# A change to a kernel

A Trainium2 kernel in raw Bass. Each change is traced through the code before it is run; then its result is given, and at the end why.

## The inputs

From the reference program:

~~~python
D_MODEL = 2048
BATCH = 1
SEQ = 512
DEPTH = 2
CHUNK = 64
N_MEM = 256
N_A_LAYERS = DEPTH // 2
N_B_LAYERS = DEPTH - N_A_LAYERS
D_RNN = 3 * D_MODEL // 4
RNN_BLOCK = 128
N_RNN_BLOCKS = D_RNN // RNN_BLOCK
CONV_WIDTH = 4
LRU_C = 8.0
SB_HEAD_DIM = 128
D_SB = 3 * D_MODEL // 4
N_SB_HEADS = D_SB // SB_HEAD_DIM
N_MEM_HEADS = 4
MEM_HEAD_DIM = 128
D_MEM = N_MEM_HEADS * MEM_HEAD_DIM
D_MIX = D_RNN + D_MEM
Q_BLOCK = 128
EPS = 1e-6
kernel_name = "yoco_rglru_stickbreaking_memory_trunk"
_drawn_inputs = setup_inputs
def setup_inputs(seed: int = 0) -> dict:
    key = jax.random.key(seed)
    ks = jax.random.split(key, 24)
    f32 = jnp.float32
    def normal(k, shape, scale):
        return jax.random.normal(k, shape, f32) * scale
    def gain(k, shape):
        return 1.0 + 0.02 * jax.random.normal(k, shape, f32)
    a_pow = jax.random.uniform(ks[13], (N_A_LAYERS, D_RNN), f32, 0.9, 0.999)
    s = a_pow ** (1.0 / LRU_C)
    lru_lambda = jnp.log(s) - jnp.log1p(-s)
    return {
        "x": normal(ks[0], (BATCH, SEQ, D_MODEL), 1.0),
        "mem": normal(ks[1], (BATCH, N_MEM, D_MODEL), 1.0),
        "mem_norm": gain(ks[2], (D_MODEL,)),
        "w_mem_kv": normal(ks[3], (DEPTH, D_MODEL, 2 * D_MEM), D_MODEL ** -0.5),
        "norm_a": gain(ks[4], (N_A_LAYERS, D_MODEL)),
        "w_in_a": normal(ks[5], (N_A_LAYERS, D_MODEL, 2 * D_RNN + 2 * D_MEM), D_MODEL ** -0.5),
        "conv_w": normal(ks[6], (N_A_LAYERS, CONV_WIDTH, D_RNN), CONV_WIDTH ** -0.5),
        "conv_b": normal(ks[7], (N_A_LAYERS, D_RNN), 0.01),
        "w_rec_gate": normal(ks[8], (N_A_LAYERS, N_RNN_BLOCKS, RNN_BLOCK, RNN_BLOCK), RNN_BLOCK ** -0.5),
        "b_rec_gate": normal(ks[9], (N_A_LAYERS, D_RNN), 0.01),
        "w_in_gate": normal(ks[10], (N_A_LAYERS, N_RNN_BLOCKS, RNN_BLOCK, RNN_BLOCK), RNN_BLOCK ** -0.5),
        "b_in_gate": normal(ks[11], (N_A_LAYERS, D_RNN), 0.01),
        "lru_lambda": lru_lambda,
        "w_out_a": normal(ks[12], (N_A_LAYERS, D_MIX, D_MODEL), D_MIX ** -0.5),
        "kv_norm": gain(ks[14], (D_MODEL,)),
        "w_kv": normal(ks[15], (D_MODEL, 2 * D_SB), D_MODEL ** -0.5),
        "norm_b": gain(ks[16], (N_B_LAYERS, D_MODEL)),
        "w_in_b": normal(ks[17], (N_B_LAYERS, D_MODEL, 2 * D_SB + 2 * D_MEM), D_MODEL ** -0.5),
        "w_out_b": normal(ks[18], (N_B_LAYERS, D_SB + D_MEM, D_MODEL), (D_SB + D_MEM) ** -0.5),
        "final_norm": gain(ks[19], (D_MODEL,)),
    }
def setup_inputs(seed=0):
    import zlib
    import numpy as np
    out = dict(_drawn_inputs(seed))
    spreads = {}
    factors = {'mem_norm': 8.0,
     'norm_a': 6.601,
     'b_rec_gate': 8.0,
     'b_in_gate': 8.0,
     'kv_norm': 8.0,
     'norm_b': 8.0,
     'final_norm': 2.916}
    for name, (base, spread) in spreads.items():
        noise = np.random.default_rng([zlib.crc32(name.encode()), seed]).standard_normal(out[name].shape)
        drawn = base * np.exp(spread * noise) if base else spread * noise
        out[name] = __import__('jax').numpy.asarray(drawn.astype(out[name].dtype))
    for name, factor in factors.items():
        out[name] = (out[name] * factor).astype(out[name].dtype)
    return out
~~~

## The kernel

This version passes the check below. Parts that the changes do not touch are left out, as marked.

~~~python
from contextlib import ExitStack
import concourse.bass as bass
from concourse import mybir
P = 128
T = 512
D = 2048
NK = D // P
KS = 4
C = 512
NT = T // P
M = 256
NMB = M // P
# ... lines 13 to 29 left out
KQ = NK // 2
# ... lines 31 to 33 left out
VC = DR // 2
# ... lines 35 to 37 left out
F_MEM, F_X = 0, 4
# ... lines 39 to 52 left out
        self.eng, self.sem, self.base, self.n = eng, sem, 0, 0
# ... lines 54 to 59 left out
    def link(self, ins):
        self.wait(self.mark(ins))
# ... lines 62 to 64 left out
    def leave(self, turns):
        assert self.n == self.per, self.n
        self.base, self.n = self.total + turns * self.per, 0
def trunk(nc, x, x_t, mem, mem_t, gain_cols, chan_cols, w_mem_kv, w_in_a, w_rec_gate, w_in_gate,
          w_out_a, w_kv, w_in_b, w_out_b, final_norm, out):
# ... lines 70 to 76 stand in the diff
    y2_dram = nc.dram_tensor("y2_scratch", [NK, P, T], F32, kind="Internal").ap()
    h_dram = nc.dram_tensor("h_scratch", [T, D], F32, kind="Internal").ap()
    h_v = h_dram.rearrange("(t p) n -> p t n", p=P)
    sums_dram = nc.dram_tensor("weight_sums", [4, 4, KQ * P, C], F32, kind="Internal").ap()
    def weights(s, n):
        w = (woa, wob)[s]
        b11, b12, b21, b22 = (w[KQ * P * r:KQ * P * (r + 1), C * (2 * n + c):C * (2 * n + c + 1)]
                              for r in range(2) for c in range(2))
        return (b11, b12, b21, b22, *(sums_dram[2 * s + n, m] for m in range(4)))
    ht_dram = nc.dram_tensor("ht_scratch", [NK, P, T], F32, kind="Internal").ap()
    v_sums = nc.dram_tensor("value_sums", [KQ * P, 4 * VC], F32, kind="Internal").ap()
    def value_weights(n):
# ... lines 89 to 92 left out
        at = VC * ("p5", "p7", "p4", "p6").index(name)
        return v_sums[k:k + P, at:at + VC]
    kv_dram = nc.dram_tensor("kv_scratch", [NB, P, 4, T], F32, kind="Internal").ap()
    with ExitStack() as ctx:
        def sb(name, shape, dt=F32):
            return ctx.enter_context(nc.sbuf_tensor(name, shape, dt))
        def sem(name):
            return ctx.enter_context(nc.semaphore(name))
        act_hi = sb("act_hi", [P, NK, T], F32R)
        act_lo = sb("act_lo", [P, NK, T], F32R)
        w_hi = sb("w_hi", [P, 2, KS, C], F32R)
        w_lo = sb("w_lo", [P, 2, KS, C], F32R)
# ... lines 105 to 110 stand in the diff
        vm = sb("vm", [P, 2, NMB, MH * P])
        XR = 4 * (T + 4)
        work_at = nc.sbuf_base
        work = sb("work", [P, XR + 8 * 2048])
        assert nc.sbuf_base - work_at >= 4 * (XR + 8 * 2048) and f_at + 4 * 4096 <= work_at
# ... lines 116 to 120 left out
        def split_at(name, shape, n, offset=0):
            at = f_at if n is None else work_at + 4 * (XR + 2048 * n)
            return nc.alloc_sbuf_tensor_at(name, shape, F32R, offset=at + 4 * offset)
# ... lines 124 to 156 left out
        def h_rows(q, t, k):
            c, second = H_UNITS[q]
            at = P * (2 * second + k)
# ... lines 160 to 185 left out
        def quad(rows, k=KQ):
# ... lines 187 to 197 left out
        ident = sb("ident", [P, P])
        ones = sb("ones", [P, P])
# ... lines 200 to 207 left out
        g_mem, g_a, g_kv, g_b = (gains[:, 16 * n:16 * n + 16] for n in range(4))
# ... lines 209 to 219 left out
        rinv = sb("rinv", [P, 4])
        main = ctx.enter_context(nc.psum_tensor("main", [P, 4, C], F32))
        aux = ctx.enter_context(nc.psum_tensor("aux", [P, 4, C], F32))
        def v_psum(i):
# ... lines 224 to 231 stand in the diff
        sumsq_ready = sem("sumsq_ready")
        hi_ready = sem("hi_ready")
        lo_ready = sem("lo_ready")
        slab_done = sem("slab_done")
# ... lines 236 to 263 left out
        fill_hi = sem("fill_hi")
        fill_lo = sem("fill_lo")
        const_ready = sem("const_ready")
        const_step = sem("const_step")
# ... lines 268 to 338 left out
        def _(sp):
            extra = [0]
            def load_slab(G, j, src, rows=None):
                if not (isinstance(G, int) and 4 * G + j < 2):
                    sp.wait_ge(lo_ready, 4 * (4 * G + j - 1 + extra[0]))
# ... lines 344 to 353 stand in the diff
                        load_slab(G, j, w[:, bass.ds(col, C)])
                for j in range(4):
                    if G0 == G_B and j < 2:
                        sp.wait_ge(v_lo, (V_TILES - 2, V_TILES)[j])
                    load_slab(G0, j, w[:, 0:C])
                    if G0 == G_A and j == 0:
                        load_fill(F_X + 3, x_tv[3])
                    if G0 == G_A and j < 2:
                        sp.dma_start(x_nat[:, 2 + j, :], x_v[:, 2 + j, :]).then_inc(nat_loaded[2], 16)
                with sp.Fori(0, NPAIR - 1) as i:
                    group(2 * i + (G0 + 1), C * i + DR)
                    group(2 * i + (G0 + 2), C * i + C)
# ... lines 366 to 379 stand in the diff
                        sp.dma_start(chan[:], chan_cols).then_inc(chan_loaded, 16)
                    if 4 * m + j in (3, 4):
                        t = 4 * m + j - 3
                        sp.dma_start(mem_nat[:, t, :], mem_v[:, t, :]).then_inc(nat_loaded[0], 16)
                    if m in (1, 2) and j == 2:
                        load_fill(F_X + m - 1, x_tv[m - 1])
                    if m == 3 and j == 0:
                        load_fill(F_X + 2, x_tv[2])
                    if m == 3 and j in (1, 3):
                        sp.dma_start(x_nat[:, j // 2, :], x_v[:, j // 2, :]).then_inc(nat_loaded[1], 16)
            load_in(wa, G_A)
            def load_proj(s, u):
# ... lines 392 to 397 left out
                if u < 5 or u >= 8:
                    sp.wait_ge(lo_ready, 4 * (U_PROJ[s] + u - (1 if u < 6 else 3)))
                sp.dma_start(proj_raw[RAW[u]], w[C * c:C * (c + 1), :].rearrange("(k p) n -> p k n", p=P)
                             ).then_inc(proj_loaded[RAW[u]], 16)
            def load_quad(y, dst, k0, k, tok, loaded):
                sp.dma_start(dst, y[k0:k0 + k, :, tok:tok + HALF].rearrange("k p t -> p k t")).then_inc(loaded, 16)
            def load_out(s, y):
                sp.wait_ge(y_stored, 64 * s + 32)
                if s == 0:
                    sp.wait_ge(fill_lo, 4 * (F_X + 4))
# ... lines 408 to 411 left out
                sp.wait_ge(y_stored, 64 * s + 48)
                sp.wait_ge(mkv_lo, 4 * s + 4)
                load_quad(y, q_12[s][0], KQ, 4, 0, q12_loaded[0])
                load_quad(y, q_22[s][0], KQ, 4, HALF, q22_loaded[0])
                sp.wait_ge(sums_made[2 * s], 16 * 32)
                load_proj(s, 2)
                sp.wait_ge(a_lo, 20 * s + 4)
# ... lines 419 to 422 left out
                sp.wait_ge(y_stored, 64 * s + 64)
# ... lines 424 to 427 left out
                sp.wait_ge(sums_made[2 * s + 1], 16 * 32)
                for u in range(14, N_PROJ):
                    load_proj(s, u)
                    if u == 15:
                        sp.wait_ge(sum_ready, 6 * s + 6)
# ... lines 433 to 435 left out
            def load_value(n):
                if n in (1, 2):
                    sp.wait_ge(lo_ready, 4 * (4 * (G_KV + 2) + 3 + extra[0]))
                elif n in (3, 4, 5):
                    sp.wait_ge(lo_ready, 4 * (4 * (G_KV + 2) + 4 + extra[0]))
                elif n:
                    sp.wait_ge(v_lo, n - 4)
                if n == 3 * KQ:
                    for m in range(2):
                        sp.wait_ge(ts_stored[m], 8 * KQ)
                sp.dma_start(v_raw[v_slot(n)], value_weights(n)).then_inc(v_loaded[v_slot(n)], 16)
            for i in range(12):
                load_slab(G_KV + i // 4, i % 4, w_kv[:, C * (i // 4):C * (i // 4) + C])
# ... lines 449 to 452 left out
            for t in range(NT):
                for half in range(2):
                    sp.wait_ge(scaled[half], t + 1)
                    sp.dma_start(out_v[:, t, 1024 * half:1024 * half + 1024],
                                 h2[:, t, 2 * half:2 * half + 2].rearrange("p c n -> p (c n)")).then_inc(out_stored, 16)
# ... lines 458 to 467 stand in the diff
                                    pattern=[[-1, P]], channel_multiplier=1).then_inc(const_ready, 1)
            nc.gpsimd.affine_select(out=m_keep[:], in_=m_keep[:], compare_op=ALU.is_ge, fill=0.0, base=0,
                                    pattern=[[1, P]], channel_multiplier=-1).then_inc(const_ready, 1)
            nc.gpsimd.affine_select(out=m_beta[:], in_=m_beta[:], compare_op=ALU.is_gt, fill=0.0, base=0,
                                    pattern=[[-1, P]], channel_multiplier=1).then_inc(const_ready, 1)
            def move(n, dst, src, op):
                for r in range(4):
                    rows = slice(2 * P * r, 2 * P * r + 2 * P)
                    pool.dma_start(dst[rows], src[rows], accum_op=op).then_inc(sums_made[n], 16)
# ... lines 477 to 492 left out
            def store_value(m):
                pool.wait_ge(vo_lo, 2 * m + 2)
                for r in range(2):
                    for t in range(2):
                        at = P * (2 * (m // 2) + t)
# ... lines 498 to 500 left out
            pool.wait_ge(sumsq_ready, NMB + NT)
# ... lines 502 to 530 left out
        def _(act):
            extra = [0]
            def split(G, j, gain=None):
                if not (isinstance(G, int) and 4 * G + j < 2):
                    act.wait_ge(slab_done, 4 * G + j - 1 + extra[0])
                act.wait_ge(w_loaded[j % 2], 16 * (2 * G + j // 2 + 1))
# ... lines 537 to 550 left out
            def h_fill(q):
# ... lines 552 to 561 left out
                nc.scalar.activation(raw, banks, ACT.Copy).then_inc(h_raw, 1)
                act.wait_ge(h_raw, q + 1)
                act.wait_ge(slab_done, U_PROJ[0] + (20 if q < 4 else N_PROJ))
                for k in range(2):
                    kk = ks.start + k
                    nc.scalar.activation(act_hi[:, kk, :], raw[:, k, :], ACT.Copy, scale=g_kv[:, kk:kk + 1]
                                         ).then_inc(h_hi, 1)
            def fill_t(f, c, dst, width, freed=None):
# ... lines 570 to 577 stand in the diff
                                                accum_out=ss[:, t, c:c + 1])
                last.then_inc(sumsq_ready, 1)
            def proj_split(s, u):
                act.wait_ge(slab_done, U_PROJ[s] + u - 1)
                act.wait_ge(proj_loaded[RAW[u]], 16 * raw_loads(s, u))
                for k in (0, 2):
                    nc.scalar.activation(w_hi[:, u % 2, k:k + 2, :], proj_raw[RAW[u]][:, k:k + 2, :], ACT.Copy
                                         ).then_inc(hi_ready, 2)
            def y_split(src, slot, h):
                ks, tok = place(slot, h)
                nc.scalar.activation(act_hi[:, ks, tok], src, ACT.Copy).then_inc(a_hi, 1)
            def y_quad(src, slot):
                for h in range(2):
                    y_split(src[:, 4 * h:4 * h + 4, :], slot, h)
            def root(n, k=4):
                act.wait_ge(ms_ready, n)
                nc.scalar.activation(rms[:, 0:k], ms[:, 0:k], ACT.Sqrt).then_inc(rms_ready, 1)
            def keys_out(L):
                act.wait_ge(kmt_done, L + 1)
                for n in range(2):
# ... lines 598 to 615 stand in the diff
                        if j:
                            fill_t(F_MEM + j, j, memt_hi, M)
                            split(0, j, g_mem)
                        if j == 3:
                            split(1, 0, g_mem)
                            act.wait_ge(lam_in, 1)
                            nc.scalar.activation(lt[:, 1, :], lt[:, 0, :], ACT.Exp).then_inc(lam_exp, 1)
                        continue
                    split_next(m, j, g_mem, g_mem if m < 3 else g_a)
                    if m == 1 and j == 1:
                        act.wait_ge(nat_loaded[0], 32)
                        for t in range(NMB):
# ... lines 628 to 636 left out
            def x_squares(t):
                act.wait_ge(nat_loaded[1 + t // 2], 32)
                act.wait_ge(sumsq_ready, NMB + t)
                squares_of(x_nat, t)
            def mem_scores(L, n):
                act.wait_ge(nmx_ready, 4 * L + n + 1)
                for t in range(NT):
                    last = nc.scalar.activation(pm[:, t, :], aux[:, t // 2, M * (t % 2):M * (t % 2) + M], ACT.Exp,
                                                bias=nmx[:, t:t + 1], scale=SCALE, accum_out=rsum[:, t:t + 1])
                last.then_inc(p_exp, 1)
            def mem_probs_out(L, n):
                act.wait_ge(pt_done, 4 * L + n + 1)
                for m in range(NMB):
                    nc.scalar.activation(pmt_hi[:, m, :], aux[:, 2 + m, :], ACT.Copy).then_inc(pt_hi, 1)
            def mem_head(L, n):
                nc.scalar.activation(mk_hi[:, n % 2, :], km[:, L, n, :], ACT.Copy)
                nc.scalar.activation(mv_hi[:, n % 2, :, :], vm[:, L, :, P * n:P * n + P], ACT.Copy).then_inc(mkv_hi, 1)
            def queries(G, b):
                act.wait_ge(bank_free, 4 * G + b - 7)
                nc.scalar.activation(q_hi[:, b, :], xr[:, b, 3:3 + T], ACT.Copy).then_inc(q_hi_ready, 1)
# ... lines 657 to 662 left out
            def mem_branch(L, G, gain, n_y, y):
                for j in range(4):
# ... lines 665 to 682 left out
                    if j == 2:
                        act.wait_ge(k1_loaded[0], 32 * L + 16)
                        act.wait_ge(slab_done, 4 * G + 2 + extra[0])
# ... lines 686 to 698 left out
            def project(s, late, load_r, u_r):
                p_1 = main[:, 0:2, :], aux[:, 0:2, :]
                def copy_p1(n):
                    act.wait_ge(slab_done, U_PROJ[s] + LAST[n]["p1"] + 1)
                    nc.scalar.activation(s1, p_1[n], ACT.Copy).then_inc(p1_copied, 1)
                for u in range(3, N_PROJ):
# ... lines 705 to 707 left out
                    if u == u_r[0]:
                        act.wait_ge(lo_ready, 4 * (U_PROJ[s] + 6))
# ... lines 710 to 749 left out
            with act.Fori(0, NPAIR) as i:
                for q in range(2):
                    G = 2 * i + (G_A + 1 + q)
                    for j in range(4):
# ... lines 754 to 775 left out
                        if slot == 3:
                            act.wait_ge(gates_read, 4 * i + 4)
                            for b in range(4):
                                nc.scalar.activation(th[:, b, :], ra[:, b, :], ACT.Tanh,
                                                     scale=c_pos[:, bass.ds(4 * i + b, 1)])
                            for b in range(4):
                                nc.scalar.activation(ra[:, b, :], ra[:, b, :], ACT.Exp,
                                                     scale=c_neg[:, bass.ds(4 * i + b, 1)]).then_inc(decay_ready, 1)
# ... lines 784 to 825 left out
            def scale_ht(c):
# ... lines 827 to 829 left out
                for k in range(4):
                    rows = h_raw_at[c][:, k, :]
# ... lines 832 to 1004 left out
            def load_h2(n):
                act.wait_ge(y_stored, 128)
                if n < 4:
                    act.dma_start(h2[:, :, n, :], h_v[:, :, C * n:C * n + C]).then_inc(h2_loaded[n], 16)
# ... lines 1009 to 1011 left out
            def square(n, row, col, at):
                if n >= 4:
                    act.wait_ge(sq_ready, n - 3)
                nc.scalar.activation(sq_junk[:, n % 4, 0:T], h2[:, row, col, :], ACT.Square,
                                     accum_out=ss[:, row, at:at + 1]).then_inc(sq_ready, 1)
# ... lines 1017 to 1034 left out
            def row_scale(t):
                act.wait_ge(scale_ready, max(t, 1))
                o = h2[:, t, 0:2, :]
                nc.scalar.activation(o, o, ACT.Copy, scale=rstd[:, t:t + 1]).then_inc(scaled[0], 1)
# ... lines 1039 to 1043 left out
            for t in range(2):
                quadrant_squares(3, 1, 0, (t,))
                act.wait_ge(sq_ready, 15 + t)
                nc.scalar.activation(rms[:, 2 + t:3 + t], ss[:, 2 + t, 3:4], ACT.Sqrt, bias=mx[:, 2 + t:3 + t],
                                     scale=1.0 / D).then_inc(rms_ready, 1)
                row_scale(2 + t)
        @blk.vector
        def _(dve):
# ... lines 1052 to 1054 left out
            def split(G, j, gain=None, hooks=()):
                if gain is None:
                    for k in (0, 2):
# ... lines 1058 to 1060 left out
                        V.tensor_tensor(w_lo[:, j % 2, k:k + 2, :], w_raw[:, j % 2, k:k + 2, :],
                                        w_hi[:, j % 2, k:k + 2, :].bitcast(F32), ALU.subtract).then_inc(lo_ready, 2)
                    return
                for k in range(KS):
# ... lines 1065 to 1067 left out
                    lo, hi = w_lo[:, j % 2, k, :], w_hi[:, j % 2, k, :].bitcast(F32)
                    V.scalar_tensor_tensor(lo, w_raw[:, j % 2, k, :], gain[:, KS * j + k:KS * j + k + 1], hi,
                                           ALU.mult, ALU.subtract).then_inc(lo_ready, 1)
# ... lines 1071 to 1075 left out
            def h_fill(q):
                c, second = H_UNITS[q]
                dve.wait_ge(h_hi, 2 * q + 2)
                for k in (2 * second, 2 * second + 1):
                    kk = 4 * c + k
                    last = V.scalar_tensor_tensor(act_lo[:, kk, :], h_raw_at[c][:, k, :], g_kv[:, kk:kk + 1],
                                                  act_hi[:, kk, :].bitcast(F32), ALU.mult, ALU.subtract)
# ... lines 1083 to 1090 stand in the diff
            def proj_split(s, u, hooks=()):
                for k in (0, 2):
                    if k in hooks:
                        hooks[k]()
                    dve.wait_ge(hi_ready, 4 * (U_PROJ[s] + u) + k + 2)
                    V.tensor_tensor(w_lo[:, u % 2, k:k + 2, :], proj_raw[RAW[u]][:, k:k + 2, :],
                                    w_hi[:, u % 2, k:k + 2, :].bitcast(F32), ALU.subtract).then_inc(lo_ready, 2)
            def y_split(s, n, src, slot, h):
                ks, tok = place(slot, h)
                dve.wait_ge(a_hi, 20 * s + n + 1)
                V.tensor_tensor(act_lo[:, ks, tok], src, act_hi[:, ks, tok].bitcast(F32), ALU.subtract
                                ).then_inc(a_lo, 1)
            def y_quad(s, n, src, slot):
                for h in range(2):
                    y_split(s, n + h, src[:, 4 * h:4 * h + 4, :], slot, h)
            def y_sum(s, n, dst, a, b, op):
                V.tensor_tensor(dst, a, b, op).then_inc(sum_ready, 1)
# ... lines 1108 to 1112 left out
            def bank(G, b):
                if b == 3:
                    dve.wait_ge(slab_done, 4 * G + 4 + extra[0])
# ... lines 1116 to 1141 left out
            def mem_out(m):
                for b in range(NMB):
                    if b == 0:
                        dve.wait_ge(bank_done, m + 1)
                    else:
                        dve.wait_ge(slab_done, 4 * m + 4)
# ... lines 1148 to 1161 stand in the diff
                        if j:
                            fill_t(F_MEM + j, j, memt_hi, memt_lo, M)
                            split(0, j, g_mem)
                        if j == 2:
# ... lines 1166 to 1168 left out
                        if j == 3:
                            split(1, 0, g_mem)
                        continue
                    split_next(m, j, g_mem, g_mem if m < 3 else g_a)
                    if m == 1 and j == 1:
                        mean_of(NMB, NMB)
                    if m == 1 and j == 2:
                        inverse_root(1, rstd_m, NMB)
# ... lines 1177 to 1182 left out
            def rstd_rows(n):
                inverse_root(n, rstd)
                for t in range(NT):
                    last = V.tensor_scalar(diag[:, t, 0:P], ident[:], rstd[:, t:t + 1], None, ALU.mult)
                last.then_inc(diag_ready, 1)
# ... lines 1188 to 1190 left out
            def branch_out(G, b):
                bank(G, b)
                V.tensor_tensor(xr[:, b, 3:3 + T], main[:, b, :], rstd_bc[:], ALU.mult).then_inc(bank_free, 1)
            def gate_out(G, b):
                bank(G, b)
                V.tensor_tensor(gg[:, b, :], main[:, b, :], rstd_bc[:], ALU.mult).then_inc(bank_free, 1)
# ... lines 1197 to 1200 left out
            def mem_norm_probs(L, n):
                dve.wait_ge(p_exp, 4 * L + n + 1)
                ch.link(V.reciprocal(rinv[:], rsum[:]))
                for t in range(NT):
                    last = V.tensor_scalar(pm[:, t, :], pm[:, t, :], rinv[:, t:t + 1], None, ALU.mult)
                last.then_inc(p_ready, 1)
# ... lines 1207 to 1211 left out
            def mem_head(L, n):
                dve.wait_ge(mkv_hi, 4 * L + n + 1)
                V.tensor_tensor(mk_lo[:, n % 2, :], km[:, L, n, :], mk_hi[:, n % 2, :].bitcast(F32), ALU.subtract)
                V.tensor_tensor(mv_lo[:, n % 2, :, :], vm[:, L, :, P * n:P * n + P],
                                mv_hi[:, n % 2, :, :].bitcast(F32), ALU.subtract).then_inc(mkv_lo, 1)
# ... lines 1217 to 1349 left out
            for i in range(NPAIR):
                for q in range(2):
                    G = 2 * i + (G_A + 1 + q)
                    for j in range(4):
                        slot = 4 * q + j
                        split_next(G, j, g_a, g_a)
                        if slot in (0, 1):
# ... lines 1357 to 1359 left out
                            at = {}
# ... lines 1361 to 1662 left out
            for u in range(16, N_PROJ):
                if u == 27:
                    for t in range(2):
                        product_tile("p2", t)
                        V.tensor_tensor(r11[:, t, :], main[:, t, :], r11[:, t, :], ALU.add).then_inc(quadrant, 1)
# ... lines 1668 to 1683 left out
                if u == 24:
                    for t in range(2):
                        V.tensor_tensor(r22[:, t, :], r22[:, t, :], s3[:, t, :], ALU.subtract).then_inc(quadrant, 1)
                    ch.link(V.tensor_tensor(r12, r12, s1, ALU.subtract))
                if u == 25:
                    for h in range(2):
                        y_split(1, 18 + h, q_22[1][h], 2, h)
                    dve.wait_ge(slab_done, U_PROJ[1] + LAST[1]["p3"] + 1)
# ... lines 1692 to 1710 left out
            def last_sum(t):
                product_tile("p4", t)
                V.tensor_tensor(r21[:, t, :], main[:, 2 + t, :], r21[:, t, :], ALU.add).then_inc(quadrant, 1)
# ... lines 1714 to 1742 left out
        def _(pe):
            TE = nc.tensor
            def three_passes(o, a, b, first=True, final=True):
                TE.matmul(o, a[0], b[0], start=first, stop=False)
                TE.matmul(o, a[0], b[1], start=False, stop=False)
                return TE.matmul(o, a[1], b[0], start=False, stop=final)
            extra = [0]
            def slab(G, j, form, hooks=()):
                hooks = dict(hooks)
                p = j % 2
                nt = NMB if form == "M" else 4
                for t in range(nt):
                    if t in hooks:
                        hooks[t]()
                    if form == "M":
                        o = main[:, 2 * (G % 2) + t, :]
                        if j == 0 and G >= 2:
                            pe.wait_ge(bank_free, 2 * G + t - 3)
                    else:
                        o = main[:, t, :]
                        if j == 0:
                            pe.wait_ge(bank_free, 4 * G + t - 11)
                    for k in range(KS):
# ... lines 1766 to 1773 stand in the diff
                        elif form == "N":
                            a, b = (act_hi[:, kk, P * t:P * t + P], act_lo[:, kk, P * t:P * t + P]), w
                        else:
                            a, b = [x[:, P * t:P * t + P] for x in w], (act_hi[:, kk, :], act_lo[:, kk, :])
                        last = three_passes(o, a, b, kk == 0, kk == NK - 1)
                    if j == 3 and t < nt - 1:
                        last.then_inc(bank_done, 1)
                last.then_inc(slab_done, 1)
            def h_transposed(q):
# ... lines 1783 to 1793 left out
                for k in range(2):
                    for t in range(NT):
                        last = TE.transpose(banks[:, k, P * t:P * t + P], h_rows(q, t, k), ident[:])
                last.then_inc(h_tr, 1)
            def await_fill(f):
# ... lines 1799 to 1807 stand in the diff
                    pe.wait_ge(kmt_read, L)
                for h in range(MH):
                    for b in range(NMB):
                        last = TE.transpose(aux[:, h // 2, M * (h % 2) + P * b:M * (h % 2) + P * b + P],
                                            stage[:, b, P * h:P * h + P], ident[:])
# ... lines 1813 to 1819 stand in the diff
                pe.wait_ge(diag_ready, n)
                for t in range(NT):
                    last = TE.matmul(aux[:, 3, P * t:P * t + P], ones[:], diag[:, t, 0:P], start=True, stop=True)
                last.then_inc(bc_done, 1)
            def gates(i, b):
# ... lines 1825 to 1829 left out
                for n in range(2):
                    last = three_passes(aux[:, 2 * (b % 2) + n, :], (gate_hi[:, n, b, :], gate_lo[:, n, b, :]),
                                        (xc_hi[:, b, :], xc_lo[:, b, :]))
                last.then_inc(gates_done, 1)
            def mem_scores(L, n):
# ... lines 1835 to 1841 left out
                for t in range(NT):
                    last = three_passes(aux[:, t // 2, M * (t % 2):M * (t % 2) + M],
                                        (q_hi[:, n, P * t:P * t + P], q_lo[:, n, P * t:P * t + P]),
                                        (mk_hi[:, n % 2, :], mk_lo[:, n % 2, :]))
                last.then_inc(ms_done, 1)
            def mem_transposed(L, n):
# ... lines 1848 to 1850 left out
                for m in range(NMB):
                    for t in range(NT):
                        last = TE.transpose(aux[:, 2 + m, P * t:P * t + P], pm[:, t, P * m:P * m + P], ident[:])
                last.then_inc(pt_done, 1)
            def mem_values(L, n):
                pe.wait_ge(pt_lo, 2 * (4 * L + n) + 2)
                for m in range(NMB):
                    last = three_passes(aux[:, 2, :], (mv_hi[:, n % 2, m, :], mv_lo[:, n % 2, m, :]),
                                        (pmt_hi[:, m, :], pmt_lo[:, m, :]), m == 0, m == NMB - 1)
                last.then_inc(mo_done, 1)
# ... lines 1861 to 1866 left out
            def steps(s, u, banks, slot, c, t, ks):
                k_all, tok = place(slot)
                rows = slice(tok.start + P * t, tok.start + P * t + P)
                for k in ks:
                    kk = k_all.start + KS * c + k
                    if t == 0 and k % 2 == 0:
                        pe.wait_ge(lo_ready, 4 * (U_PROJ[s] + u) + k + 2)
                    last = three_passes(banks[:, t, :], (act_hi[:, kk, rows], act_lo[:, kk, rows]),
# ... lines 1875 to 1877 left out
            def half(s, u, banks, slot, c, before=None):
                for t in range(2):
                    if before:
                        before(t)
                    last = steps(s, u, banks, slot, c, t, range(KS))
                last.then_inc(slab_done, 1)
# ... lines 1884 to 1921 left out
            for j in range(4):
                await_fill(F_X + j)
# ... lines 1924 to 1972 left out
            def value_tile(n):
# ... lines 1974 to 1978 left out
                for t in range(2):
                    rows = slice(tok.start + P * t, tok.start + P * t + P)
# ... lines 1981 to 1986 left out
                    for o, c in parts:
                        last = TE.matmul(o, a_l, w_h[:, c], start=False, stop=k == KQ - 1)
                last.then_inc(v_done, 1)
# ... lines 1990 to 2017 left out
            def stick_transposed(i, h):
                pe.wait_ge(w_ready, 4 * (4 * i + h) + 4)
                for k in range(NT):
                    bank, at = ((1, 0), (2, 0), (3, 0), (2, 384))[k]
                    for t in range(k, NT):
                        o = aux[:, bank, at + P * (t - k):at + P * (t - k) + P]
                        c = T - P * (t + 1) + P * k
                        last = TE.transpose(o, beta[:, t, c:c + P], ident[:])
                last.then_inc(wt_done, 1)
            def stick_values(i, h):
                pe.wait_ge(wt_low, 3 * (4 * i + h) + 3)
                order = [(0, 0), (0, 1), (0, 2), (3, 0), (1, 0), (3, 1), (1, 1), (3, 2), (1, 2), (2, 0), (2, 1), (2, 2)]
                for k, n in order:
                    at = (0, 512, 1024, 896)[k]
                    v = kv[:, h % 2, (2, 2, 3)[n], P * k:P * k + P]
                    w = (wt_hi, wt_lo, wt_hi)[n][:, at:at + T - P * k]
                    last = TE.matmul(aux[:, 0, P * k:T], v, w, start=(k, n) == order[0], stop=(k, n) == order[-1])
                last.then_inc(o_done, 1)
            pe.wait_ge(v_added, 2)
            for j in range(4):
                pe.wait_ge(b_lo, (KQ, KQ, NK, NK)[j])
# ... lines 2039 to 2061 left out
            steps(1, 25, m01, 1, 1, 0, range(KS)).then_inc(first_tile, 1)
            steps(1, 25, m01, 1, 1, 1, range(KS)).then_inc(slab_done, 1)
            pe.wait_ge(a_lo, 40)
            pe.wait_ge(psum_read, 25)
            steps(1, 26, m23, 2, 0, 0, range(KS))
            steps(1, 26, m23, 2, 0, 1, range(2))
            steps(1, 27, m23, 2, 1, 0, range(KS)).then_inc(first_tile, 1)
            steps(1, 26, m23, 2, 0, 1, range(2, KS))
            steps(1, 27, m23, 2, 1, 1, range(KS)).then_inc(slab_done, 2)
def kernel(**inputs):
    import concourse.bacc as bacc
    import numpy as np
    from concourse.bass_utils import run_bass_kernel_spmd
    nc = bacc.Bacc("TRN2", target_bir_lowering=False, num_devices=1, dynamic_dma_scratch_size=1024)
    def columns(v):
# ... lines 2077 to 2085 stand in the diff
    for n in ("w_mem_kv", "w_in_a", "w_rec_gate", "w_in_gate", "w_out_a", "w_kv", "w_in_b", "w_out_b", "final_norm"):
        data[n] = np.asarray(inputs[n])
    arrays, args = {}, {}
    for name, v in data.items():
        a = np.ascontiguousarray(v)
# ... lines 2091 to 2096 left out
~~~

## The check

Each version is built for the chip and then run in the instruction-level simulator with its race detector on. The run must end, and the outputs must be finite and agree with the reference within bounds. A version can fail by a data race, a semaphore race, a deadlock, NaN or inf, wrong values, a read of memory that it has not written, or a refusal by the build. The simulator fills memory that was never written with NaN and refuses most reads of bytes that still belong to an earlier tile. The race detector takes semaphore waits and drains, with what follows from them, as order. Queue order serves between TensorE's matmuls and transposes, except in the row-tile case below; on another engine it does not order a compute instruction's write after an earlier compute instruction's read, whatever the distance. It also counts as data races, when nothing orders them, two engines on one PSUM bank and 32-partition quadrant, reads included; two matmuls from different row tiles of one tiling mode into one bank and quadrant; and two Pool instructions in which different Q7 cores both read or both write the same 16 partitions, the cores being counted from each operand's start partition. A wait on an engine's compute instruction covers its earlier compute instructions. Most reads of SBUF or PSUM bytes last written under another tensor's name are refused, padding included.

## Change 1, to the kernel above

~~~diff
--- before.py
+++ after.py
@@ -70,7 +70,6 @@
     x_v = x.rearrange("b (t p) n -> (b p) t n", p=P)
     mem_v = mem.rearrange("b (t p) n -> (b p) t n", p=P)
     x_tv = x_t.rearrange("(c k p) t -> c p k t", k=4, p=P)
-    mem_tv = mem_t.rearrange("(c k p) t -> c p k t", k=4, p=P)
     out_v = out.rearrange("b (t p) n -> (b p) t n", p=P)
     wa, woa, wb, wob = w_in_a[0], w_out_a[0], w_in_b[0], w_out_b[0]
     y_dram = nc.dram_tensor("y_scratch", [NK, P, T], F32, kind="Internal").ap()
@@ -105,6 +104,9 @@
         w_raw = sb("w_raw", [P, 2, KS, C])
         f_at = nc.sbuf_base
         f_raw = sb("f_raw", [P, 2, 4, C])
+        m_flat = [f_raw[:, n].rearrange("p k t -> p (k t)")[:, 0:NK + KS * M] for n in range(2)]
+        m_raw = [flat[:, NK:].rearrange("p (k m) -> p k m", m=M) for flat in m_flat]
+        g_first = m_flat[0][:, 0:NK]
         memt_hi = act_hi[:, 8:16, :].rearrange("p a (b m) -> p (a b) m", m=M)
         memt_lo = act_lo[:, 8:16, :].rearrange("p a (b m) -> p (a b) m", m=M)
         km = sb("km", [P, 2, MH, M])
@@ -224,8 +226,8 @@
             return (aux, main)[i % 2][:].rearrange("p (t b) c -> p t (b c)", t=2)[:, :, 0:VC]
         w_loaded = [sem("w_loaded0"), sem("w_loaded1")]
         f_loaded = [sem("f_loaded0"), sem("f_loaded1")]
-        w_first = [sem("w_first0"), sem("w_first1")]
-        f_first = sem("f_first")
+        w_first = [sem(f"w_first{k}") for k in range(3)]
+        f_first = [sem("f_first0"), sem("f_first1")]
         gains_loaded = sem("gains_loaded")
         chan_loaded = sem("chan_loaded")
         nat_loaded = [sem("mem_nat_loaded"), sem("x_nat_loaded0"), sem("x_nat_loaded1")]
@@ -344,10 +346,11 @@
                 sp.dma_start(w_raw[:, j % 2, :, :],
                              src[C * j:C * (j + 1), :].rearrange("(k p) n -> p k n", p=P)
                              ).then_inc(w_loaded[j % 2], 16)
-            def load_fill(f, src, width=C):
+            def load_fill(f, src):
                 if f >= 2:
                     sp.wait_ge(fill_lo, 4 * (f - 1))
-                sp.dma_start(f_raw[:, f % 2, :, 0:width], src).then_inc(f_loaded[f % 2], 16)
+                dst = f_raw[:, f % 2] if f >= F_X else m_flat[f % 2][:, NK:]
+                sp.dma_start(dst, src).then_inc(f_loaded[f % 2], 16)
             def load_in(w, G0):
                 def group(G, col):
                     for j in range(4):
@@ -366,14 +369,17 @@
                 for q in range(2 * NPAIR - 1, 2 * NPAIR + 2):
                     group(G0 + q, in_column(q))
             w_0 = w_mem_kv[0, 0:C, 0:C].rearrange("(k p) n -> p k n", p=P)
-            for k in range(2):
-                sp.dma_start(w_raw[:, 0, k, :], w_0[:, k, :]).then_inc(w_first[k], 16)
-            sp.dma_start(f_raw[:, 0, 1:4, 0:M], mem_tv[0, :, 1:4, :]).then_inc(f_loaded[0], 16)
-            sp.dma_start(w_raw[:, 0, 2:4, :], w_0[:, 2:4, :]).then_inc(w_loaded[0], 16)
+            at = [NK + M * k for k in range(KS + 1)]
+            sp.dma_start(w_raw[:, 0, 0, :], w_0[:, 0, :]).then_inc(w_first[0], 16)
+            sp.dma_start(m_flat[0][:, at[1]:at[2]], mem_t[0, :, at[1]:at[2]]).then_inc(f_first[1], 16)
+            sp.dma_start(w_raw[:, 0, 1, :], w_0[:, 1, :]).then_inc(w_first[1], 16)
+            sp.dma_start(m_flat[0][:, at[2]:at[4]], mem_t[0, :, at[2]:at[4]]).then_inc(f_loaded[0], 16)
+            sp.dma_start(w_raw[:, 0, 2, :], w_0[:, 2, :]).then_inc(w_first[2], 16)
+            sp.dma_start(w_raw[:, 0, 3, :], w_0[:, 3, :]).then_inc(w_loaded[0], 16)
             for m in range(4):
                 for j in range(4):
                     if m == 0 and j:
-                        load_fill(F_MEM + j, mem_tv[j], M)
+                        load_fill(F_MEM + j, mem_t[j, :, NK:])
                     if m or j:
                         load_slab(m, j, w_mem_kv[m // 2, :, C * (m % 2):C * (m % 2) + C])
                     if m == 0 and j == 1:
@@ -458,10 +464,10 @@
             sp.wait_ge(out_stored, 16 * 2 * NT)
         @blk.gpsimd
         def _(pool):
+            nc.gpsimd.memset(ones[:], 1.0).then_inc(const_step, 1)
             nc.gpsimd.memset(ident[:], 0.0).then_inc(const_step, 1)
             nc.gpsimd.memset(m_keep[:], 1.0).then_inc(const_step, 1)
             nc.gpsimd.memset(m_beta[:], 1.0).then_inc(const_step, 1)
-            nc.gpsimd.memset(ones[:], 1.0).then_inc(const_step, 1)
             nc.gpsimd.memset(xr[:, :, 0:3], 0.0).then_inc(const_step, 1)
             pool.wait_ge(const_step, 5)
             nc.gpsimd.affine_select(out=ident[:], in_=ident[:], compare_op=ALU.not_equal, fill=1.0, base=0,
@@ -570,8 +576,8 @@
                 act.wait_ge(f_loaded[f % 2], 16 * (f // 2 + 1))
                 if freed is not None:
                     act.wait_ge(slab_done, freed)
-                nc.scalar.activation(dst[:, 4 * c:4 * c + 4, :], f_raw[:, f % 2, :, 0:width], ACT.Copy
-                                     ).then_inc(fill_hi, 4)
+                src = f_raw[:, f % 2] if width == T else m_raw[f % 2]
+                nc.scalar.activation(dst[:, 4 * c:4 * c + 4, :], src, ACT.Copy).then_inc(fill_hi, 4)
             def squares_of(rows, t):
                 for c in range(4):
                     last = nc.scalar.activation(four(0)[:, c, :], rows[:, t, C * c:C * c + C], ACT.Square,
@@ -598,18 +604,20 @@
                     last = nc.scalar.activation(km[:, L, 2 * n:2 * n + 2, :],
                                                 aux[:, n, :].rearrange("p (a m) -> p a m", a=2), ACT.Copy)
                 last.then_inc(kmt_read, 1)
-            act.dma_start(f_raw[:, 0, 0, 0:M], mem_tv[0, :, 0, :]).then_inc(f_first, 16)
+            act.dma_start(m_flat[0][:, 0:NK + M], mem_t[0, :, 0:NK + M]).then_inc(f_first[0], 16)
             act.dma_start(gains[:], gain_cols).then_inc(gains_loaded, 16)
-            act.wait_ge(const_step, 5)
+            act.wait_ge(const_step, 1)
             nc.scalar.activation(nmx[:], ones[:, 0:4], ACT.Square)
+            act.wait_ge(f_first[0], 16)
             for k in range(KS):
-                act.wait_ge(f_first if k == 0 else f_loaded[0], 16)
-                nc.scalar.activation(memt_hi[:, k, :], f_raw[:, 0, k, 0:M], ACT.Copy).then_inc(fill_hi, 1)
-                if k == 0:
-                    act.wait_ge(gains_loaded, 16)
-                act.wait_ge(w_first[k] if k < 2 else w_loaded[0], 16)
-                nc.scalar.activation(w_hi[:, 0, k, :], w_raw[:, 0, k, :], ACT.Copy, scale=g_mem[:, k:k + 1]
+                if k:
+                    act.wait_ge(f_first[1] if k == 1 else f_loaded[0], 16)
+                    nc.scalar.activation(memt_hi[:, k, :], m_raw[0][:, k, :], ACT.Copy
+                                         ).then_inc(fill_hi, 2 if k == 1 else 1)
+                act.wait_ge(w_first[k] if k < 3 else w_loaded[0], 16)
+                nc.scalar.activation(w_hi[:, 0, k, :], w_raw[:, 0, k, :], ACT.Copy, scale=g_first[:, k:k + 1]
                                      ).then_inc(hi_ready, 1)
+            act.wait_ge(gains_loaded, 16)
             for m in range(4):
                 for j in range(4):
                     if m == 0:
@@ -1083,8 +1091,9 @@
                 last.then_inc(h_lo, 1)
             def fill_t(f, c, hi, lo, width):
                 dve.wait_ge(fill_hi, 4 * f + 4)
-                V.tensor_tensor(lo[:, 4 * c:4 * c + 4, :], f_raw[:, f % 2, :, 0:width],
-                                hi[:, 4 * c:4 * c + 4, :].bitcast(F32), ALU.subtract).then_inc(fill_lo, 4)
+                src = f_raw[:, f % 2] if width == T else m_raw[f % 2]
+                V.tensor_tensor(lo[:, 4 * c:4 * c + 4, :], src, hi[:, 4 * c:4 * c + 4, :].bitcast(F32), ALU.subtract
+                                ).then_inc(fill_lo, 4)
             def mean_of(n, k):
                 dve.wait_ge(sumsq_ready, n)
                 mean_square(k)
@@ -1148,14 +1157,17 @@
                     dst = stage[:, b, :] if m % 2 == 0 else vm[:, m // 2, b, :]
                     ins = V.tensor_scalar(dst, main[:, 2 * (m % 2) + b, :], rstd_m[:, b:b + 1], None, ALU.mult)
                     ins.then_inc(bank_free, 1)
-            dve.wait_ge(gains_loaded, 16)
+            dve.wait_ge(f_first[0], 16)
+            ch.link(V.tensor_copy(memt_hi[:, 0, :], m_raw[0][:, 0, :]))
             for k in range(KS):
-                dve.wait_ge(fill_hi, k + 1)
-                V.tensor_tensor(memt_lo[:, k, :], f_raw[:, 0, k, 0:M], memt_hi[:, k, :].bitcast(F32), ALU.subtract
+                if k:
+                    dve.wait_ge(fill_hi, k + 1)
+                V.tensor_tensor(memt_lo[:, k, :], m_raw[0][:, k, :], memt_hi[:, k, :].bitcast(F32), ALU.subtract
                                 ).then_inc(fill_lo, 1)
                 dve.wait_ge(hi_ready, k + 1)
-                V.scalar_tensor_tensor(w_lo[:, 0, k, :], w_raw[:, 0, k, :], g_mem[:, k:k + 1],
+                V.scalar_tensor_tensor(w_lo[:, 0, k, :], w_raw[:, 0, k, :], g_first[:, k:k + 1],
                                        w_hi[:, 0, k, :].bitcast(F32), ALU.mult, ALU.subtract).then_inc(lo_ready, 1)
+            dve.wait_ge(gains_loaded, 16)
             for m in range(4):
                 for j in range(4):
                     if m == 0:
@@ -1766,8 +1778,6 @@
                         kk = KS * j + k
                         if t == 0:
                             pe.wait_ge(lo_ready, 4 * (4 * G + j + extra[0]) + k + 1)
-                        if form == "M" and t == 0 and G == 0 and j == 0:
-                            pe.wait_ge(fill_lo, k + 1)
                         w = (w_hi[:, p, k, :], w_lo[:, p, k, :])
                         if form == "M":
                             a, b = (memt_hi[:, kk, P * t:P * t + P], memt_lo[:, kk, P * t:P * t + P]), w
@@ -1799,9 +1809,20 @@
                 pe.wait_ge(fill_lo, 4 * f + 4)
             def warm_up(n):
                 for _ in range(n):
-                    TE.matmul(main[:, 3, 0:P], ones[:], ident[:], start=True, stop=True)
+                    TE.matmul(main[:, 3, 0:P], ones[:], ones[:], start=True, stop=True)
+            def first_slab():
+                for k in range(KS):
+                    pe.wait_ge(fill_lo, k + 1)
+                    pe.wait_ge(lo_ready, k + 1)
+                    for t in range(NMB):
+                        rows = slice(P * t, P * t + P)
+                        last = three_passes(main[:, t, :], (memt_hi[:, k, rows], memt_lo[:, k, rows]),
+                                            (w_hi[:, 0, k, :], w_lo[:, 0, k, :]), k == 0, False)
+                last.then_inc(slab_done, 1)
+            pe.wait_ge(const_step, 1)
+            warm_up(11)
+            first_slab()
             pe.wait_ge(const_ready, 3)
-            warm_up(9)
             def keys_transposed(L):
                 pe.wait_ge(bank_free, 4 * L + 2)
                 if L:
@@ -1813,7 +1834,9 @@
                 last.then_inc(kmt_done, 1)
             for m in range(4):
                 for j in range(4):
-                    if m == 0 and j:
+                    if m == 0 and j == 0:
+                        continue
+                    if m == 0:
                         await_fill(F_MEM + j)
                     slab(m, j, "M", {0: lambda m=m: keys_transposed(m - 2)} if (m, j) in ((2, 1), (3, 3)) else {})
             def rstd_row(n):
@@ -2077,9 +2100,10 @@
         return np.asarray(v).reshape(-1, P).T
     data = {n: np.asarray(inputs[n]) for n in ("x", "mem")}
     data["x_t"] = data["x"][0].T
-    data["mem_t"] = data["mem"][0].T
+    mem_t = data["mem"][0].T.reshape(4, KS, P, M).transpose(0, 2, 1, 3).reshape(4, P, KS * M)
     data["gain_cols"] = np.concatenate(
         [columns(v) for v in (inputs["mem_norm"], inputs["norm_a"][0], inputs["kv_norm"], inputs["norm_b"][0])], 1)
+    data["mem_t"] = np.concatenate([np.broadcast_to(columns(inputs["mem_norm"]), (4, P, NK)), mem_t], 2)
     data["chan_cols"] = np.concatenate(
         [columns(v) for v in (*inputs["conv_w"][0], inputs["conv_b"][0], inputs["b_rec_gate"][0],
                               inputs["b_in_gate"][0], inputs["lru_lambda"][0])], 1)
~~~

### Trace

**Step 1. Hunks in order.**
- Views: `mem_tv` goes.
- SBUF: `m_flat`, `m_raw`, `g_first` are views inside `f_raw`; nothing is allocated.
- Semaphores: `w_first` has three, `f_first` has two.
- SP: `load_fill` loses `width`; the opening loads are cut into six DMAs.
- Pool: the memset of `ones` comes first.
- ACT `fill_t` and the opening: it waits `const_step` 1 instead of 5, k = 0 of `memt_hi` is dropped, `g_first` replaces `g_mem`, and `gains_loaded` is awaited later.
- DVE: `fill_t` source changes; DVE copies `memt_hi[:, 0, :]` itself; `g_first` is the scalar.
- PE: the wait inside `slab` is removed; `first_slab` is new; `warm_up(11)` uses `ones` twice.
- Host: `mem_t` becomes [4, 128, 1040].

**Step 2. Shapes and host layout.** `f_raw[:, n]` is [128, 4, 512], 2048 elements flat; the first 16 + 4·256 = 1040 are `m_flat[n]`. `flat[:, NK:]` is 1024 wide, so `m_raw[n]` is [128, 4, 256]. On the host, (2048, 256) reshapes to (4, 4, 128, 256), transposes to (4, 128, 4, 256), and flattens to (4, 128, 1024). Element [c, p, 256k + m] is channel 512c + 128k + p, which is what `"(c k p) t -> c p k t"` gave. `columns(mem_norm)` is (128, 16), broadcast to (4, 128, 16), so the join on axis 2 gives 1040. `at` = [16, 272, 528, 784, 1040]. The DMAs write [0, 272), [272, 528) and [528, 1040): disjoint and complete.

Does moving `data["mem_t"]` after `gain_cols` misbind arguments? The old order was x, mem, x_t, while `trunk` takes x, x_t, mem. Positional passing could not have worked, and `args` is a dict, so binding goes by name. The binding line is left out.

**Step 3. First semaphore values.** ACT for k = 0: `wait_ge(f_first[0], 16)`, then `w_first[0]`, writes `w_hi[:, 0, 0]`, `hi_ready` = 1. For k = 1: `f_first[1]`, copy with `then_inc(fill_hi, 2)`, so `fill_hi` = 2; `w_first[1]`; `hi_ready` = 2. For k = 2: `f_loaded[0]` 16, `fill_hi` = 3, `w_first[2]`. For k = 3: `fill_hi` = 4, `w_loaded[0]` 16, `hi_ready` = 4. DVE waits `fill_hi` for 2, 3, 4 and `hi_ready` for 1 to 4; all are met by one engine's ordered increments. The later `fill_t` for f = 1 waits 8 = 4 + 4. Totals are unchanged.

Are two DMAs ever in flight on one semaphore? The next `w_loaded[0]` load is G = 0, j = 2, behind `lo_ready` 4. That value needs `hi_ready` 4, hence the first 16. The next `f_loaded[0]` load is f = 2, behind `fill_lo` 4, which needs `fill_hi` 4, hence the first 16. No count can be mixed.

**Step 4. DVE makes k = 0.** `dve.wait_ge(f_first[0], 16)` covers both the gains and m_raw k = 0. `ch.link(V.tensor_copy(memt_hi[:, 0, :], m_raw[0][:, 0, :]))` marks and waits, so the following subtract reads completed data. The Trainium skill warns that DRAIN alone does not make a same-engine read after write safe; the wait inside `link` supplies the order. Is the copy legal? It has one SBUF input and one SBUF output. DVE already produces F32R tiles such as `w_lo`, and the low part is taken from the value actually written. Does the additional mark upset `leave`'s `self.n == self.per`? It comes before the main blocks; `enter` and the definition of `ch` are left out, though nothing printed counts the chain absolutely.

**Step 5. Lifetime of `g_first` and the slot.** Does f = 2 overwrite the gains? Its destination is `m_flat[0][:, NK:]`, elements 16 to 1039, so no. It does overwrite m_raw[0] k = 0..3, behind `fill_lo` 4: DVE's four subtracts are done, its copy precedes them, and ACT's reads are covered by `fill_hi` 4. The X fill f = 4 writes all of `f_raw[:, 0]` behind `fill_lo` 12. DVE's last use of `g_first` precedes its `fill_lo` increment for f = 1, and ACT's last use is ordered by `hi_ready` 4, which DVE awaited. Slot 1, f = 3, waits `fill_lo` 8, so f = 1 has been consumed. All these bytes carry the name `f_raw`, and no memory view reads elements above 1039. `fill_t` for T uses `f_raw[:, f % 2]`, [128, 4, 512], fully written by the X load.

**Step 6. Gain columns.** `g_mem` is first used in `split(0, 1, g_mem)`. Both ACT and DVE execute `wait_ge(gains_loaded, 16)` after the opening loop and before it. `g_first[:, k:k + 1]` has the values of `g_mem[:, k:k + 1]` for k = 0..3.

**Step 7. Constants.** `const_step` 1: can another memset supply it? All increments come from Pool in order, and an instruction completes only when all eight cores finish, so the second cannot complete before the first. `ones` is therefore written for ACT's `nmx` and PE's warm-up. What lost its cover when ACT stopped waiting for 5? The candidates are `ident`, the masks and `xr[:, :, 0:3]`. Pool waits `const_step` 5 before its affine selects, PE waits `const_ready` 3 after `first_slab`, and `slab(0, 1)` raises `slab_done` to 2 only after that. ACT and DVE touch `xr`, `diag` and the masks only in much later work, ordered after many slabs. `keys_transposed` and the transposes use `ident` after the PE wait. Between the openings and slab 1, the printed code uses none of them; DVE lines 1166-1168 are left out.

**Step 8. PE `first_slab`.** For k = 0, `fill_lo` 1 gives memt hi and lo for k = 0, both DVE's; `lo_ready` 1 gives w lo and, through `hi_ready` 1, w hi. For k = 1..3 the same holds with k + 1, where ACT's `memt_hi` is reached through `fill_hi`. t = 0 goes to `main` bank 0, t = 1 to bank 1. `k == 0` starts each bank's group once, and interleaving is harmless because the groups lie in different banks. `final` is False, and slab (0, 3) closes with kk = 15. The loop's `continue` skips (0, 0), so `slab_done` gets its single increment and kk 0..3 are not added twice. The removed wait belonged only to that slab; j = 1..3 use `await_fill`.

Warm-up writes `main` bank 3 columns 0..127 before anything reads it; m = 1 reopens banks 2 and 3 with start. PE queue order serves between these matmuls.

**Step 9. Cycles.** PE's first slab needs DVE and ACT; they need only DMAs and, through `const_step` 1, Pool's memset of `ones`. ACT's `split(0, 2)` needs `slab_done` 1, which comes without `const_ready`. SP's loads wait on `lo_ready` 4 and `fill_lo` 4, both reachable. No cycle appears. Two additional semaphores are asked for; the total is not printed.

**Step 10. Weighing.** No fault was found. The riskiest new access is DVE's own `memt_hi[:, 0, :]`, read back at once; `ch.link` closes it, and PE's `fill_lo` 1 covers it. Next comes the weakened `const_step` wait, closed by `pe.wait_ge(const_ready, 3)` ahead of slab 1. Residual risk lies in the unseen lines. The forecast is a pass.

Verdict before the run: it passes the check (chance of passing: 90 in 100).

### Result

The version passed the check. It also gave the right result on a Trainium2 chip.

## Why change 1 passed

A near version failed with a semaphore race:

~~~text
SemaphoreRace: Activation (I-926) increments semaphore 159:fill_hi from 1 to 2 and is not ordered after DVE (I-2583)'s wait for it >= 1, which can be met by DVE (I-2581) (incremented it to 1) and also by this update: on hardware the wait may pass after either.
~~~

From that version to this one:

~~~diff
--- before.py
+++ after.py
@@ -613,5 +613,6 @@
                 if k:
                     act.wait_ge(f_first[1] if k == 1 else f_loaded[0], 16)
-                    nc.scalar.activation(memt_hi[:, k, :], m_raw[0][:, k, :], ACT.Copy).then_inc(fill_hi, 1)
+                    nc.scalar.activation(memt_hi[:, k, :], m_raw[0][:, k, :], ACT.Copy
+                                         ).then_inc(fill_hi, 2 if k == 1 else 1)
                 act.wait_ge(w_first[k] if k < 3 else w_loaded[0], 16)
                 nc.scalar.activation(w_hi[:, 0, k, :], w_raw[:, 0, k, :], ACT.Copy, scale=g_first[:, k:k + 1]
@@ -1158,7 +1159,8 @@
                     ins.then_inc(bank_free, 1)
             dve.wait_ge(f_first[0], 16)
-            V.tensor_copy(memt_hi[:, 0, :], m_raw[0][:, 0, :]).then_inc(fill_hi, 1)
+            ch.link(V.tensor_copy(memt_hi[:, 0, :], m_raw[0][:, 0, :]))
             for k in range(KS):
-                dve.wait_ge(fill_hi, k + 1)
+                if k:
+                    dve.wait_ge(fill_hi, k + 1)
                 V.tensor_tensor(memt_lo[:, k, :], m_raw[0][:, k, :], memt_hi[:, k, :].bitcast(F32), ALU.subtract
                                 ).then_inc(fill_lo, 1)
~~~

The weak place is the first block of `memt_hi`, which DVE now makes and reads back at once, while ACT makes the other three.

The near version let both engines raise `fill_hi`: `V.tensor_copy(memt_hi[:, 0, :], m_raw[0][:, 0, :]).then_inc(fill_hi, 1)` on DVE, and 1 for each of k = 1, 2, 3 on ACT. ACT's k = 1 copy is ordered neither after DVE's wait for `fill_hi >= 1` nor after the increment by DVE's copy that this wait counts. If it finished first, its increment could meet that wait with DVE's copy unfinished. The message names this pair: DVE I-2581 raised the count to 1, ACT I-926 raised it to 2, and either can satisfy I-2583. That rule comes from the message.

In the passing version only ACT raises `fill_hi` here: `then_inc(fill_hi, 2 if k == 1 else 1)` gives 2, 3, 4. DVE skips the wait at k = 0, and its waits for 2, 3, 4 have one source. The total is still 4, so the later wait `4 * f + 4` is 8 for f = 1.

The wait still has to be replaced, because the Trainium skill on VectorE says its DRAIN does not make a same-engine read after write safe. `ch.link(...)` marks the copy and waits for it. PE reaches the same block through `fill_lo` 1, raised by the later subtract.

The trace in hindsight. The forecast was right. Steps 3 and 4 decided it: step 3 counted `fill_hi` as 2, 3, 4 with DVE's waits "met by one engine's ordered increments", which is what the near version lacked, and step 4 closed the read-back with `link`.

Steps 2, 4, 7 and 9 leaned on unseen lines: argument binding, the definition of `ch`, the DVE lines between the opening and slab 1, and the semaphore total. The simulator's pass settles these for the build and the check; the reported chip run shows a right result there too. Step 3 did not ask what an increment by DVE would have done.

To carry over. When one block of a tile moves to another engine, check that on the counting semaphore each increment that a wait does not count is ordered after that wait or after the increments it counts, that later totals are kept, and that a read-back on the same Vector engine stands behind a wait or an explicit drain that covers the write.
